# A change to a kernel

A Trainium2 kernel in raw Bass. Each change is traced through the code before it is run; then its result is given, and at the end why.

## The inputs

From the reference program:

~~~python
D_MODEL = 1024
BATCH = 1
SEQ = 256
DEPTH = 1
DEC_BATCH = 8
DEC_SEQ = 1
PAST_LEN = 1024
PAGE_SIZE = 128
N_HEADS_A = 8
HEAD_DIM_A = 64
MOBA_BLOCK = 256
MOBA_TOPK = 3
N_HEADS_B = 4
HEAD_DIM_B = 64
V_DIM_B = 2 * HEAD_DIM_B
WIDTH_A = N_HEADS_A * HEAD_DIM_A
WIDTH_B = N_HEADS_B * 2 * HEAD_DIM_B
D_IN = 3 * WIDTH_A + 3 * WIDTH_B + 2 * D_MODEL
D_FF = 2816
N_MOD = 9
Q_BLOCK = 128
RMS_EPS = 1e-6
kernel_name = "hybrid_moba_diffattn_macaron_step"
~~~

The reference program's inputs, by name, type and shape:

~~~text
x_prompt: float32 [1, 256, 1024]
x_sample: float32 [8, 1, 1024]
cache_k_moba: float32 [1, 80, 128, 8, 64]
cache_v_moba: float32 [1, 80, 128, 8, 64]
cache_k_diff: float32 [1, 80, 128, 4, 128]
cache_v_diff: float32 [1, 80, 128, 4, 128]
page_table: int32 [8, 8]
c_prompt: float32 [1, 1024]
c_sample: float32 [8, 1024]
w_ada: float32 [1, 1024, 9216]
b_ada: float32 [1, 9216]
norm_ffn1: float32 [1, 1024]
ffn1_w_gate: float32 [1, 1024, 2816]
ffn1_w_up: float32 [1, 1024, 2816]
ffn1_w_down: float32 [1, 2816, 1024]
norm_mix: float32 [1, 1024]
w_in: float32 [1, 1024, 5120]
qn_moba: float32 [1, 64]
kn_moba: float32 [1, 64]
qn_diff: float32 [1, 64]
kn_diff: float32 [1, 64]
lambda_q1: float32 [1, 64]
lambda_k1: float32 [1, 64]
lambda_q2: float32 [1, 64]
lambda_k2: float32 [1, 64]
subln_diff: float32 [1, 128]
w_branch_moba: float32 [1, 512, 1024]
w_branch_diff: float32 [1, 512, 1024]
w_out: float32 [1, 1024, 1024]
norm_ffn2: float32 [1, 1024]
ffn2_w_gate: float32 [1, 1024, 2816]
ffn2_w_up: float32 [1, 1024, 2816]
ffn2_w_down: float32 [1, 2816, 1024]
~~~

## The kernel

This version passes the check below. Parts that the changes do not touch are left out, as marked.

~~~python
from contextlib import ExitStack
import numpy as np
import concourse.bass as bass
from concourse import mybir
F32 = mybir.dt.float32
F32R = mybir.dt.float32r
I32 = mybir.dt.int32
ALU = mybir.AluOpType
ACT = mybir.ActivationFunctionType
AX = mybir.AxisListType
P = 128
D = 1024
KC = D // P
TP = 256
TS = 8
T = TP + TS
FF = 2816
FC = FF // P
NPAIR = FC // 2
NMOD = 9
PAST = 1024
PAGE = 128
NPG = PAST // PAGE
NPHYS = 80
EPS = 1e-6
LAM_INIT = 0.2
UNIT = 2048
SLOTS = 4
ADAC = NMOD * D // 512
KVS = 2
RW = 152
BIG = 1e30
W_FF1, W_DN1 = 0, 22
W_QKV, W_GATE, W_BR, W_OUT = 34, 46, 54, 58
W_FF2, W_DN2 = 62, 84
ADA_PRO = 4
def stream_plan():
    plan = []
    ada = lambda c: [("ada", c, 0), ("ada", c, 1)]
    for c in range(ADA_PRO):
        plan += ada(c)
    for i in range(NPAIR):
        plan += [("w", W_FF1 + 2 * i)] + ada(ADA_PRO + i) + [("w", W_FF1 + 2 * i + 1)]
    for i in range(2):
        plan += [("w", W_DN1 + 6 * i + u) for u in range(6)] + ada(ADA_PRO + NPAIR + i)
    plan += [("w", W_QKV + u) for u in range(6)] + ada(ADAC - 1)
    plan += [("w", n) for n in range(W_QKV + 6, W_DN2 + 12)]
    return plan
PLAN = stream_plan()
POS = {key: i for i, key in enumerate(PLAN)}
def slot_of(key):
    return POS[key] % SLOTS
def landed(key):
    return 16 * (POS[key] // SLOTS + 1)
CW = {}
def _columns():
    at = 0
    for name, w in (("ident", 128), ("blockdiag", 128), ("ones", 128), ("half", 2), ("sel9", 9), ("sel8", 8),
                    ("negslope", 1), ("pageslope", 8), ("coef1", 1), ("coeflam", 1), ("rowA", 1), ("tri", 16),
                    ("dist", 384), ("distrow", 128), ("maskA", 512), ("maskB", 512)):
        CW[name] = (at, w)
        at += w
    return at
NCONST = _columns()
def slope_of_row(j):
    return 2.0 ** -(j + 1) if j < 8 else 2.0 ** (-2.0 * ((j - 8) // 2 + 1))
def constants():
    c = np.zeros((P, NCONST), np.float32)
    def put(name, a):
        c[:, CW[name][0]:CW[name][0] + CW[name][1]] = a
    p = np.arange(P)
    put("ident", np.eye(P))
    put("blockdiag", p[:, None] // 64 == p[None] // 64)
    put("ones", 1.0)
    put("half", np.stack([p < 64, p >= 64], 1))
    put("sel9", (p[:, None] % 32) == np.arange(9)[None])
    put("sel8", (p[:, None] // 16) == np.arange(8)[None])
    slope = np.array([slope_of_row(r % 16) for r in p])
    put("negslope", -slope[:, None])
    put("pageslope", slope[:, None] * 128.0 * np.arange(8)[None])
    isb1 = ((p % 16) >= 8) & (p % 2 == 1)
    put("coef1", (~isb1)[:, None])
    put("coeflam", isb1[:, None])
    put("rowA", ((p % 16) < 8)[:, None])
    n = np.arange(4)
    put("tri", np.broadcast_to((n[None, :] < n[:, None]).reshape(1, 16), (P, 16)))
    k = np.arange(256)
# ... lines 88 to 97 left out
class Chain:
    def __init__(self, eng, sem):
        self.eng, self.sem, self.base, self.n = eng, sem, 0, 0
    def link(self, ins):
        ins.then_inc(self.sem, 1)
        self.n += 1
        self.eng.wait_ge(self.sem, self.base + self.n)
    def enter(self, i, first, per):
        self.base, self.n, self.per = self.n + (i - first) * per, 0, per
        self.at = self.base
    def leave(self, before, count):
        assert self.n == self.per
        self.base, self.n = 0, before + count * self.per
def build(nc, A, O):
    ctx = ExitStack()
    with ctx:
        at = [((nc.sbuf_base + 31) // 32) * 32]
        end = nc.sbuf_usable_end
        def place(name, shape, dt=F32, where=None):
            size = int(np.prod(shape[1:])) * 4
            where = where if where is not None else at
            h = nc.alloc_sbuf_tensor_at(name, shape, dt, offset=where[0])
            where[0] = (where[0] + size + 31) // 32 * 32
            assert where[0] <= end, (name, where[0], end)
            return h
        def sem(name):
            return ctx.enter_context(nc.semaphore(name))
# ... lines 125 to 153 left out
        kv = [[place(f"kv{a}{s}", [P, 4, 512], where=r) for s in range(KVS)] for a in "AB"]
        qT = place("qT", [P, KC, T], where=r)
        kT = place("kT", [P, KC, T], where=r)
        vtok = place("vtok", [P, 2, D], where=r)
        vtoks = place("vtoks", [TS, D], where=r)
        gT = place("gT", [P, 2 * KC, T], where=r)
        stat = place("stat", [P, 64], where=r)
        sall = place("sall", [P, NPG, RW], where=r)
        area = r[0]
        r = [area]
        vT = place("vT", [P, 2, T], where=r)
        kst = place("kst", [P, 2, 256], where=r)
        ksts = place("ksts", [TS, 256], where=r)
        sqb = place("sqb", [P, 2, T], where=r)
        r = [area]
        kTs = [[place(f"kTs{a}{s}", [P, 512], where=r) for s in range(2)] for a in "AB"]
        r = [area]
        prob = place("prob", [P, PAST], where=r)
        b0 = place("b0", [P, P], where=r)
        ecur = place("ecur", [P, P], where=r)
# ... lines 174 to 177 left out
        om = place("om", [P, 2, 512], where=r)
        r = [pts_at]
        pts = [place(f"pts{h}", [P, 384], where=r) for h in range(2)]
        qblk = place("qblk", [P, P], where=r)
        ncur = place("ncur", [P, 1], where=r)
        ev0 = place("ev0", [P, P], where=r)
        r = [area]
        osq = place("osq", [P, 4, T], where=r)
        bank = ctx.enter_context(nc.psum_tensor("bank", [P, 8, 512], F32))
        def C(name, lo=0, hi=None):
            a, w = CW[name]
            return const[:, a + lo:a + (w if hi is None else hi)]
        ident = C("ident")
# ... lines 191 to 203 left out
        s_lamsum, s_lamexp = sem("lambda_sums"), sem("lambda_exp")
        s_proj, s_nsum, s_nvar, s_nrstd, s_qk = sem("proj_out"), sem("head_squares_summed"), sem("head_variance"), sem("head_rstd"), sem("qk_ready")
        s_turn, s_tok, s_rowout = sem("kv_turned"), sem("kv_tokens_ready"), sem("kv_rows_stored")
        s_qblk, s_kTp = sem("q_blocks_ready"), [sem(f"k_turned{a}") for a in "AB"]
        s_kv = [[sem(f"kv_landed{a}{s}") for s in range(KVS)] for a in "AB"]
        s_kTs, s_kS = [sem(f"k_turned_ready{a}") for a in "AB"], [sem(f"k_scored{a}") for a in "AB"]
        s_red = sem("scores_ready")
        s_sig, s_sigend = sem("gate_out"), sem("last_gates_ready")
        s_ecur, s_cur = sem("current_products"), sem("current_scores")
        s_lT, s_logit, s_prob, s_pscaled, s_diag = sem("scores_turned"), sem("logits_ready"), sem("probs_ready"), sem("probs_scaled"), sem("diag_ready")
        s_dps, s_dcur = sem("current_weights_psum"), sem("current_weights_ready")
        s_pT, s_pTs = sem("probs_turned"), sem("probs_turned_ready")
        s_pv, s_pvd, s_om, s_ext = sem("v_used"), sem("sample_out"), sem("sample_masked"), sem("sample_extracted")
# ... lines 217 to 222 left out
        s_vch, s_ach = sem("vector_steps"), sem("scalar_steps")
# ... lines 224 to 227 left out
        def km(w):
            return w[0].rearrange("(k p) n -> p k n", p=P)
        def ff_block(w, i):
            return km(w)[:, :, bass.ds(i * 256, 256)]
        def fixed_block(n):
# ... lines 233 to 245 left out
            return km(A["w_out"])[:, :, c:c + 256], KC, 256
        def half_view(tensor, key, t):
            n = key[1]
            nk, w = (KC, 256) if W_FF1 <= n < W_DN1 or W_FF2 <= n < W_DN2 else fixed_block(n)[1:]
            return tensor[:, 0:nk * w].rearrange("p (k n) -> p k n", k=nk)[:, :, t * w // 2:(t + 1) * w // 2]
        def half_done(n, t):
            return 2 * n + t + 1
        CACHE_K = (A["cache_k_moba"][0].rearrange("n t h d -> n t (h d)"), A["cache_k_diff"][0].rearrange("n t h d -> n t (h d)"))
        CACHE_V = (A["cache_v_moba"][0].rearrange("n t h d -> n t (h d)"), A["cache_v_diff"][0].rearrange("n t h d -> n t (h d)"))
        def load_half(eng, ab, cache, s, half, use):
            for q in range(4):
                g = 4 * half + q
                page = eng.value_load(A["page_table"][s:s + 1, g:g + 1], min_val=0, max_val=NPHYS - 1)
                eng.dma_start(kv[ab][use % KVS][:, q, :], cache[bass.ds(page, 1)].rearrange("a t d -> (a t) d")).then_inc(s_kv[ab][use % KVS], 16)
        def kv_landed(use):
            return 64 * (use // KVS + 1)
        def kv_load(eng, ab, use):
            s, half = divmod(use % 16, 2)
            prev = use - KVS
            if 0 <= prev < 16:
                eng.wait_ge(s_kTs[ab], 4 * prev + 4)
            elif prev >= 16:
                eng.wait_ge(s_pv, 2 * (prev - 16) + ab + 1)
            load_half(eng, ab, (CACHE_K if use < 16 else CACHE_V)[ab], s, half, use)
        def turned_page(eng, ab, s, g, copy):
            eng.wait_ge(s_kTp[ab], NPG * s + g + 1)
            if NPG * s + g >= 2:
                eng.wait_ge(s_kS[ab], NPG * s + g - 1)
            copy(kTs[ab][g % 2][:, :], bank[:, 2 + 2 * (g % 2) + ab, :]).then_inc(s_kTs[ab], 1)
        def gate(eng, s, func):
            eng.wait_ge(s_gemm, half_done(W_GATE + s, 1))
            b = 2 if s == 7 else 0
            nc.scalar.activation(gT[:, 2 * s:2 * s + 2, :], bank[:, b:b + 2, 0:T], func).then_inc(s_sig, 1)
        @block.sync
        def _(sp):
            def slot_free(key, shift=0):
                if POS[key] < SLOTS:
                    return
                prev = PLAN[POS[key] - SLOTS]
                if prev[0] == "ada":
                    sp.wait_ge(s_ada, prev[1] + 1 + shift)
                else:
                    sp.wait_ge(s_lo, half_done(prev[1], 1) + 2 * shift)
            def load_ada(c, half, key, shift=0):
                slot_free(key, shift)
                src = A["w_ada"][0].rearrange("(k p) n -> p k n", p=P)[:, 4 * half:4 * half + 4, bass.ds(c * 512, 512)]
                s = slot_of(key)
                sp.dma_start(raw[s][:, :].rearrange("p (k n) -> p k n", k=4), src).then_inc(s_raw[s], 16)
            def load_w(n):
                src, nk, w = fixed_block(n)
                slot_free(("w", n))
                s = slot_of(("w", n))
                sp.dma_start(raw[s][:, 0:nk * w].rearrange("p (k n) -> p k n", k=nk), src).then_inc(s_raw[s], 16)
            def load_ff(w, i, key, shift=0):
                slot_free(key, shift)
                s = slot_of(key)
                sp.dma_start(raw[s][:, :].rearrange("p (k n) -> p k n", k=KC), ff_block(w, i)).then_inc(s_raw[s], 16)
# ... lines 303 to 305 left out
            def ff1_step(i, first, rate):
                d = i - first if rate else 0
                load_ff(gate_w[0], i, ("w", W_FF1 + 2 * first), 2 * d)
                load_ada(ADA_PRO + i, 0, ("ada", ADA_PRO + first, 0), d)
                load_ada(ADA_PRO + i, 1, ("ada", ADA_PRO + first, 1), d)
                load_ff(up_w[0], i, ("w", W_FF1 + 2 * first + 1), 2 * d)
# ... lines 312 to 341 left out
            def ff2_pair(i, key_pair, d):
                load_ff(gate_w[1], i, ("w", W_FF2 + 2 * key_pair), 2 * d)
                load_ff(up_w[1], i, ("w", W_FF2 + 2 * key_pair + 1), 2 * d)
# ... lines 345 to 384 left out
        def _(a):
# ... lines 386 to 389 left out
            def hi(n, t, key=None, d=0):
                key = key or ("w", n)
                s = slot_of(key)
                a.wait_ge(s_raw[s], landed(key) + 16 * d)
                if not (isinstance(n, int) and n < 2):
                    recut = isinstance(n, int) and n in (W_BR, W_BR + 1, W_OUT, W_OUT + 1)
                    a.wait_ge(s_gemm, half_done(n, 1 if recut else t) - 4)
                nc.scalar.activation(half_view(whi[key[1] % 2], key, t), half_view(raw[s], key, t), ACT.Copy).then_inc(s_hi, 1)
            def ada_row(c):
                a.wait_ge(s_ada, c + 1)
                if not (isinstance(c, int) and c == 0):
                    a.wait_ge(s_sel, c)
                nc.scalar.activation(adarow[:, :], bank[:, 4, :], ACT.Copy).then_inc(s_adarow, 1)
            def squares(cb, ready, count):
                a.wait_ge(ready, count)
                nc.scalar.activation(work[:, 2 * cb:2 * cb + 2, :], x[:, 2 * cb:2 * cb + 2, :], ACT.Square).then_inc(s_sq, 1)
            def root(ap, ready, count, done):
                a.wait_ge(ready, count)
                nc.scalar.activation(ap, ap, ACT.Sqrt).then_inc(done, 1)
            def norm_hi(t):
                sh = 3 * t * KC
                for c in range(KC):
                    a.wait_ge(s_h, KC * t + c + 1)
                    nc.scalar.activation(hhi[:, c, 0:TP], work[:, c, 0:TP], ACT.Identity, bias=mod[:, sh + c, 0:1]).then_inc(s_hhi, 1)
            def silu(i, base, pairs):
                a.wait_ge(s_gemm, half_done(base + 2 * i, 1))
                if not (isinstance(i, int) and i + pairs == 0):
                    a.wait_ge(s_act, pairs + i)
                nc.scalar.activation(sil[:, :, :], bank[:, 0:2, 0:T], ACT.Silu).then_inc(s_sil, 1)
            def act_hi(i, pairs):
                a.wait_ge(s_act, pairs + i + 1)
                nc.scalar.activation(ahi[:, bass.ds(2 * i, 2), :], act[:, :, :], ACT.Copy).then_inc(s_ahi, 1)
            def ff_turn(i, base, pairs, key_i, d, ada):
                k = lambda u: ("w", base + 2 * key_i + u)
                hi(base + 2 * i + 1, 1, k(1), d)
                silu(i, base, pairs)
                if ada:
                    ada_row(ADA_PRO + i)
                hi(base + 2 * i + 2, 0, k(2), d)
                hi(base + 2 * i + 2, 1, k(2), d)
                hi(base + 2 * i + 3, 0, k(3), d)
                act_hi(i, pairs)
# ... lines 432 to 450 left out
            def y_out(cb):
                a.wait_ge(s_yT, cb + 1)
                nc.scalar.activation(yst[:, :, cb * 256:cb * 256 + 256], bank[:, 4, :].rearrange("p (a n) -> p a n", a=2), ACT.Copy).then_inc(s_ys, 1)
                nc.scalar.activation(ysts[:, cb * 256:cb * 256 + 256], bank[0:TS, 5, 0:256], ACT.Copy).then_inc(s_ys, 1)
            def down(first, ada):
                for m in range(3, 27 if ada else 24):
                    if ada and m == 17:
                        ada_row(ADA_PRO + NPAIR)
                    if not ada and m in (14, 20):
                        y_out((m - 14) // 6)
                    if ada and m in (11, 17, 23):
                        squares((m - 11) // 6, s_xup, (m - 11) // 6 + 1)
                    hi(first + m // 2, m % 2)
# ... lines 464 to 469 left out
            for u in range(12):
# ... lines 471 to 489 left out
                else:
                    if toks:
                        a.wait_ge(s_turn, toks)
                    nc.scalar.activation(vT[:, :, :], src, ACT.Copy).then_inc(s_proj, 1)
                if kind > 0:
                    toks += 1
            for s in range(TS):
# ... lines 497 to 499 left out
                elif s <= 6:
                    gate(a, s - 1, ACT.Sigmoid)
                for g in range(NPG):
                    turned_page(a, 0, s, g, lambda out, in_: nc.scalar.activation(out, in_, ACT.Copy))
                if s < 6:
                    hi(W_GATE + s + 1, 1)
                    hi(W_GATE + s + 2, 0)
# ... lines 507 to 513 left out
            gate(a, 7, ACT.Copy)
            a.wait_ge(s_logit, 1)
            nc.scalar.activation(prob[:, :], prob[:, :], ACT.Exp, bias=stat[:, 3:4], accum_out=stat[:, 4:5])
            nc.scalar.activation(stat[:, 5:6], ncur[:, :], ACT.Exp, bias=stat[:, 3:4]).then_inc(s_prob, 1)
            def prompt_exp(c):
                for h in range(2):
                    a.wait_ge(s_plog, 2 * c + h + 1)
                    o = 16 * h + 16
                    nc.scalar.activation(plog[h][:, 0:128], plog[h][:, 0:128], ACT.Exp, bias=stat[:, o + 3:o + 4], accum_out=stat[:, o + 5:o + 6])
                    nc.scalar.activation(plog[h][:, 128:384], plog[h][:, 128:384], ACT.Exp, bias=stat[:, o + 4:o + 5],
                                         accum_out=stat[:, o + 6:o + 7]).then_inc(s_pexp, 1)
            a.wait_ge(s_pT, 1)
            nc.scalar.activation(sall[:, :, 0:P], bank[:, 6:8, :].rearrange("p a (g r) -> p (a g) r", g=4), ACT.Copy).then_inc(s_pTs, 1)
            a.wait_ge(s_dps, 1)
            nc.scalar.activation(dcur[:, 0:P], bank[0:TS, 3, 0:P], ACT.Copy).then_inc(s_dcur, 1)
            npp = 0
            prompt_exp(0)
            for c in range(KC):
                for h in range(2 if c < 4 else 1):
                    npp += 1
                    a.wait_ge(s_ppT, npp)
                    if c:
                        a.wait_ge(s_po, c)
                    nc.scalar.activation(pts[h][:, :], bank[:, 6 + h, 0:384], ACT.Copy).then_inc(s_pps, 1)
                if c + 1 < KC:
                    prompt_exp(c + 1)
                a.wait_ge(s_po, c + 1)
                nc.scalar.activation(work[:, c, 0:TP], bank[:, 2, 0:TP], ACT.Copy).then_inc(s_pout, 1)
            a.wait_ge(s_samp, 1)
            a.wait_ge(s_pout, KC)
            nc.scalar.activation(osq[:, :, :], work[:, 4:8, :], ACT.Square).then_inc(s_osq, 1)
            nc.scalar.activation(hhi[:, 0:4, :], work[:, 0:4, :], ACT.Copy).then_inc(s_ohi, 1)
            nc.scalar.activation(gT[:, 12:16, :], gT[:, 12:16, :], ACT.Sigmoid).then_inc(s_sigend, 1)
            root(osq[:, :, :], s_ovar, 1, s_orstd)
            a.wait_ge(s_o, 1)
            nc.scalar.activation(hhi[:, 4:8, :], work[:, 4:8, :], ACT.Copy).then_inc(s_ohi, 1)
            for m in range(4, 10):
                hi(W_BR + m // 2, m % 2)
            a.wait_ge(s_mix, 1)
            nc.scalar.activation(ahi[:, 0:4, :], gT[:, 0:4, :], ACT.Copy).then_inc(s_ahi, 1)
            hi(W_OUT + 1, 0)
            hi(W_OUT + 1, 1)
            a.wait_ge(s_mix, 2)
            nc.scalar.activation(ahi[:, 4:8, :], gT[:, 4:8, :], ACT.Copy).then_inc(s_ahi, 1)
            for m in range(4, 11):
                if m in (6, 8, 10):
# ... lines 560 to 573 left out
        def _(v):
            ch = Chain(v, s_vch)
            dve = nc.vector
            def lo(n, t, key=None, d=0):
                key = key or ("w", n)
                s = slot_of(key)
                v.wait_ge(s_raw[s], landed(key) + 16 * d)
                v.wait_ge(s_hi, half_done(n, t))
                dve.tensor_tensor(half_view(wlo[key[1] % 2], key, t), half_view(raw[s], key, t), half_view(whi[key[1] % 2], key, t).bitcast(F32),
                                  ALU.subtract).then_inc(s_lo, 1)
            def mod_add(c):
                v.wait_ge(s_sel, c + 1)
                b = par[:, bass.ds(R_BADA + 4 * c, 4)].unsqueeze(2).broadcast_to([P, 4, 9])
                dve.tensor_tensor(mod[:, bass.ds(4 * c, 4), :], bank[:, 5, 0:36].rearrange("p (t m) -> p t m", t=4), b, ALU.add).then_inc(s_mod, 1)
            def coefficients(t, row):
                m0 = (3 * t + 1) * KC
                gain = par[:, row:row + KC].unsqueeze(2).broadcast_to([P, KC, 9])
                ch.link(dve.scalar_tensor_tensor(out=mod[:, m0:m0 + KC, :], in0=mod[:, m0:m0 + KC, :], scalar=1.0, in1=gain, op0=ALU.add, op1=ALU.mult))
            def variance(t):
                v.wait_ge(s_ssum, t + 1)
                ch.link(dve.tensor_scalar(rstd[:, 0, :], bank[:, 6, 0:T], 1.0 / D, EPS, ALU.mult, ALU.add))
                dve.reciprocal(rstd[:, 0, :], rstd[:, 0, :]).then_inc(s_var, 1)
# ... lines 596 to 604 left out
                def scaled(c):
                    dve.scalar_tensor_tensor(out=work[:, c, 0:TP], in0=x[:, c, 0:TP], scalar=mod[:, sc + c, 0:1], in1=rstd[:, 0, 0:TP],
                                             op0=ALU.mult, op1=ALU.mult).then_inc(s_h, 1)
# ... lines 608 to 615 left out
            def act_mul(i, base, pairs):
                v.wait_ge(s_sil, pairs + i + 1)
                v.wait_ge(s_gemm, half_done(base + 2 * i + 1, 1))
                dve.tensor_tensor(act[:, :, :], sil[:, :, :], bank[:, 2:4, 0:T], ALU.mult).then_inc(s_act, 1)
            def act_lo(i, ahis):
                v.wait_ge(s_ahi, ahis + i + 1)
                dve.tensor_tensor(alo[:, bass.ds(2 * i, 2), :], act[:, :, :], ahi[:, bass.ds(2 * i, 2), :].bitcast(F32), ALU.subtract).then_inc(s_alo, 1)
            def ff_turn(i, base, pairs, ahis, key_i, d, ada):
                k = lambda u: ("w", base + 2 * key_i + u)
                lo(base + 2 * i + 1, 1, k(1), d)
                lo(base + 2 * i + 2, 0, k(2), d)
                lo(base + 2 * i + 2, 1, k(2), d)
                lo(base + 2 * i + 3, 0, k(3), d)
                act_mul(i, base, pairs)
                act_lo(i, ahis)
                if ada:
                    mod_add(ADA_PRO + i)
            def x_update(b, m0, gate):
                g = gate * KC + m0
                if x_update.n:
                    v.wait_ge(s_xup, x_update.n)
                x_update.n += 1
                for t in range(2):
                    dve.scalar_tensor_tensor(out=x[:, m0 + t, 0:TP], in0=bank[:, b + t, 0:TP], scalar=mod[:, g + t, 0:1], in1=x[:, m0 + t, 0:TP],
                                             op0=ALU.mult, op1=ALU.add)
                ch.link(dve.tensor_tensor(tmps[:, :, :], bank[:, b:b + 2, TP:T], mod[:, g:g + 2, 1:9], ALU.mult))
                dve.tensor_tensor(x[:, m0:m0 + 2, TP:T], x[:, m0:m0 + 2, TP:T], tmps[:, :, :], ALU.add).then_inc(s_xup, 1)
# ... lines 643 to 651 left out
            dve.tensor_scalar(misc[:, 2:4], C("half"), misc[:, 0:1], None, ALU.mult).then_inc(s_par, 1)
# ... lines 653 to 698 left out
            def head_variance(u):
                v.wait_ge(s_nsum, nk)
                if nk > 1:
                    v.wait_ge(s_qk, nk - 1)
                ch.link(dve.tensor_scalar(rstd[:, :, :], bank[:, 6:8, 0:T], 1.0 / 64, EPS, ALU.mult, ALU.add))
                dve.reciprocal(rstd[:, :, :], rstd[:, :, :]).then_inc(s_nvar, 1)
            def head_norm(u):
                ab, kind, p = u // 6, u % 6 // 2, u % 2
                v.wait_ge(s_nrstd, nk)
                dst = (qT, kT)[kind][:, 4 * ab + 2 * p:4 * ab + 2 * p + 2, :]
                g = 8 + 2 * kind + ab
                dve.scalar_tensor_tensor(out=dst, in0=dst, scalar=misc[:, g:g + 1], in1=rstd[:, :, :], op0=ALU.mult, op1=ALU.mult).then_inc(s_qk, 1)
            def tokens(u):
                ab, kind, p = u // 6, u % 6 // 2, u % 2
                v.wait_ge(s_turn, tk)
                f0 = 512 * ab + 256 * p
                if kind == 1 and tk > 1:
                    v.wait_ge(s_rowout, 32 * (tk - 1))
                dst = kst[:, :, :] if kind == 1 else vtok[:, :, f0:f0 + 256]
                dsts = ksts[:, :] if kind == 1 else vtoks[:, f0:f0 + 256]
                dve.tensor_copy(dst, bank[:, 4, :].rearrange("p (a n) -> p a n", a=2)).then_inc(s_tok, 1)
                dve.tensor_copy(dsts, bank[0:TS, 5, 0:256]).then_inc(s_tok, 1)
# ... lines 721 to 737 left out
                if u == 8:
                    mod_add(ADAC - 1)
            v.wait_ge(s_qk, 8)
            qv = qblk[:, :].rearrange("p (s c h) -> p s c h", s=TS, h=2)
            for h in range(2):
                ins = dve.tensor_scalar(qv[:, :, :, h], qT[:, :, TP:T].rearrange("p c s -> p s c"), C("half", h, h + 1), None, ALU.mult)
            ins.then_inc(s_qblk, 1)
            v.wait_ge(s_turn, 8)
            prod = work[:, 0, 0:64].rearrange("p (c s) -> p c s", c=KC)
            ch.link(dve.tensor_tensor(prod, qT[:, :, TP:T], kT[:, :, TP:T], ALU.mult))
            for h in range(2):
                ins = dve.tensor_scalar(ev0[:, :].rearrange("p (s c h) -> p s c h", s=TS, h=2)[:, :, :, h], prod.rearrange("p c s -> p s c"), C("half", h, h + 1), None, ALU.mult)
            ins.then_inc(s_ecur, 1)
            v.wait_ge(s_mod, ADAC)
            coefficients(2, R_N3)
            ch.link(dve.tensor_scalar(mod[:, 8 * KC:9 * KC, :], mod[:, 8 * KC:9 * KC, :], 0.5, None, ALU.mult))
            v.wait_ge(s_cur, 1)
            dve.tensor_copy(ncur[:, :], bank[:, 7, 0:1]).then_inc(s_qblk, 1)
            def scores(s):
                v.wait_ge(s_kS[0], NPG * s + NPG)
                v.wait_ge(s_kS[1], NPG * s + NPG)
                dve.tensor_copy(sall[:, :, 16 * s:16 * s + 16], bank[:, 6 + s % 2, 0:P].rearrange("p (g j) -> p g j", g=NPG)).then_inc(s_red, 1)
            v.wait_ge(s_rowout, 16 * 16)
            for s in range(TS):
                for g in range(NPG):
                    turned_page(v, 1, s, g, dve.tensor_copy)
                    if g == 1 and s:
                        scores(s - 1)
                if s < 6:
                    lo(W_GATE + s + 1, 1)
                    lo(W_GATE + s + 2, 0)
                if s == 6:
                    lo(W_GATE + 7, 1)
            scores(TS - 1)
            ch.link(dve.tensor_scalar(b0[:, :], C("distrow"), C("negslope"), None, ALU.mult))
            v.wait_ge(s_lT, 1)
            blk = stat[:, 8:12]
            ch.link(dve.tensor_reduce(blk, bank[:, 4:6, :].rearrange("p a (b n) -> p (a b) n", n=256), AX.X, ALU.add))
            bm = blk.unsqueeze(1).broadcast_to([P, 4, 4])
            bn = blk.unsqueeze(2).broadcast_to([P, 4, 4])
            gt = stat[:, 16:32].rearrange("p (n m) -> p n m", n=4)
# ... lines 779 to 785 left out
            ch.link(dve.tensor_scalar(stat[:, 12:16], stat[:, 12:16], C("rowA"), None, ALU.mult))
            pen = stat[:, 12:16].unsqueeze(2).broadcast_to([P, 4, 2])
            ch.link(dve.tensor_tensor(stat[:, 48:56].rearrange("p (b g) -> p b g", b=4), C("pageslope").rearrange("p (b g) -> p b g", b=4), pen, ALU.add))
            for g in range(NPG):
                ins = dve.scalar_tensor_tensor(out=prob[:, 128 * g:128 * g + 128], in0=bank[:, 4 + g // 4, 128 * (g % 4):128 * (g % 4) + 128],
                                               scalar=stat[:, 48 + g:49 + g], in1=b0[:, :], op0=ALU.add, op1=ALU.add)
            ch.link(ins)
            ch.link(dve.tensor_reduce(stat[:, 2:3], prob[:, :], AX.X, ALU.max))
            ch.link(dve.tensor_tensor(stat[:, 2:3], stat[:, 2:3], ncur[:, :], ALU.max))
            dve.tensor_scalar(stat[:, 3:4], stat[:, 2:3], -1.0, None, ALU.mult).then_inc(s_logit, 1)
            lo(W_BR, 0)
            lo(W_BR, 1)
            v.wait_ge(s_prob, 1)
            ch.link(dve.tensor_tensor(stat[:, 6:7], stat[:, 4:5], stat[:, 5:6], ALU.add))
            ch.link(dve.reciprocal(stat[:, 6:7], stat[:, 6:7]))
            ch.link(dve.tensor_tensor(stat[:, 6:7], stat[:, 6:7], misc[:, 7:8], ALU.mult))
            dve.tensor_scalar(prob[:, :], prob[:, :], stat[:, 6:7], None, ALU.mult).then_inc(s_pscaled, 1)
            ch.link(dve.tensor_tensor(stat[:, 5:6], stat[:, 5:6], stat[:, 6:7], ALU.mult))
            dve.tensor_scalar(ecur[:, :], ident, stat[:, 5:6], None, ALU.mult).then_inc(s_diag, 1)
            ch.link(dve.memset(dcur[:, :], 0.0))
            dve.memset(sall[:, :, P:RW], 0.0).then_inc(s_diag, 1)
            lo(W_BR + 1, 0)
            lo(W_BR + 1, 1)
            def prompt_logits(c):
                for h in range(2):
                    j = 2 * c + h
                    v.wait_ge(s_psc, j + 1)
                    o = 16 * h + 16
                    if c:
                        v.wait_ge(s_ppT, min(2 * c, 8) + max(c - 4, 0))
                    ch.link(dve.scalar_tensor_tensor(out=plog[h][:, :], in0=C("dist"), scalar=-slope_of_row(j), in1=bank[:, h, 0:384], op0=ALU.mult, op1=ALU.add))
                    ch.link(dve.tensor_reduce(stat[:, o:o + 3], plog[h][:, :].rearrange("p (a n) -> p a n", n=128), AX.X, ALU.max))
                    ch.link(dve.tensor_tensor(stat[:, o + 1:o + 2], stat[:, o + 1:o + 2], stat[:, o + 2:o + 3], ALU.max))
                    dve.tensor_scalar(stat[:, o + 3:o + 5], stat[:, o:o + 2], -1.0, None, ALU.mult).then_inc(s_plog, 1)
            prompt_logits(0)
            for c in range(KC):
# ... lines 822 to 844 left out
            v.wait_ge(s_ext, TS)
            dve.tensor_copy(work[:, :, TP:T], bank[:, 3, 0:64].rearrange("p (c s) -> p c s", c=KC)).then_inc(s_samp, 1)
            v.wait_ge(s_pout, KC)
            v.wait_ge(s_ohi, 1)
# ... lines 849 to 857 left out
            for q in range(4):
# ... lines 859 to 871 left out
                else:
                    ch.link(ins)
                    ga = gT[:, 4 * half:4 * half + 4, :]
                    dve.tensor_tensor(ga, ga, g, ALU.add).then_inc(s_mix, 1)
            for half in range(2):
                v.wait_ge(s_ahi, NPAIR + half + 1)
# ... lines 878 to 896 left out
        def _(pe):
            mm = nc.tensor.matmul
            def product(b, slot, k, w, col, xh, xl, start, stop):
                wh = whi[slot][:, k * w + col:k * w + col + P]
                wl = wlo[slot][:, k * w + col:k * w + col + P]
                out = bank[:, b, 0:T]
                mm(out, wh, xh, start=start, stop=False)
                mm(out, wh, xl, start=False, stop=False)
                return mm(out, wl, xh, start=False, stop=stop)
            def block_half(b, n, parity, half, xh, xl, nk=KC, w=256, k0=0, first=True, last=True, chunks=None):
                pe.wait_ge(s_lo, half_done(n, half))
                per = w // P // 2
                for t in range(half * per, half * per + per):
                    for k in range(nk):
                        if chunks and t == 0:
                            pe.wait_ge(chunks[0], chunks[1](k))
                        ins = product(b + t, parity, k, w, t * P, xh[:, k0 + k, :], xl[:, k0 + k, :], first and k == 0, last and k == nk - 1)
                ins.then_inc(s_gemm, 1)
            def ada(c, key_c=None, d=0):
                key_c = c if key_c is None else key_c
                if not (isinstance(c, int) and c == 0):
                    pe.wait_ge(s_adarow, c)
                for half in range(2):
                    key = ("ada", key_c, half)
                    s = slot_of(key)
                    pe.wait_ge(s_raw[s], landed(key) + 16 * d)
                    for j in range(4):
                        ins = mm(bank[32 * j:32 * j + 32, 4, :], csilu[:, 4 * half + j, :], raw[s][:, 512 * j:512 * j + 512], start=(half == 0), stop=(half == 1))
                ins.then_inc(s_ada, 1)
            def ada_turn(c):
                pe.wait_ge(s_adarow, c + 1)
                if not (isinstance(c, int) and c == 0):
                    pe.wait_ge(s_mod, c)
                for t in range(4):
                    ins = mm(bank[:, 5, 9 * t:9 * t + 9], adarow[:, P * t:P * t + P], C("sel9"), start=True, stop=True)
                ins.then_inc(s_sel, 1)
            def norm_sum(t, cb):
                pe.wait_ge(s_sq, 4 * t + cb + 1)
                for c in (2 * cb, 2 * cb + 1):
                    ins = mm(bank[:, 6, 0:T], C("ones"), work[:, c, :], start=(c == 0), stop=(c == KC - 1))
                if cb == 3:
                    ins.then_inc(s_ssum, 1)
# ... lines 939 to 964 left out
            def ff_gate(i, n, pairs, chunks=None):
                if not (isinstance(i, int) and i + pairs == 0):
                    pe.wait_ge(s_sil, pairs + i)
                for t in range(2):
                    block_half(0, n, 0, t, hhi, hlo, chunks=chunks)
            def ff_up(i, n, pairs):
                if not (isinstance(i, int) and i + pairs == 0):
                    pe.wait_ge(s_act, pairs + i)
                for t in range(2):
                    block_half(2, n, 1, t, hhi, hlo)
            def ff1_turn(i, key_i, d, chunks=None):
                ff_gate(i, W_FF1 + 2 * i, 0, chunks)
                ada(ADA_PRO + i, ADA_PRO + key_i, d)
                ff_up(i, W_FF1 + 2 * i + 1, 0)
                ada_turn(ADA_PRO + i)
# ... lines 980 to 1012 left out
            def y_turn(cb):
                pe.wait_ge(s_xup, 8 + cb + 1)
                if cb:
                    pe.wait_ge(s_ys, 2 * cb)
                for t in range(2):
                    for tt in range(2):
                        nc.tensor.transpose(bank[:, 4, 256 * tt + P * t:256 * tt + P * t + P], x[:, 2 * cb + t, P * tt:P * tt + P], ident)
                    ins = nc.tensor.transpose(bank[0:TS, 5, P * t:P * t + P], x[:, 2 * cb + t, TP:T], ident)
                ins.then_inc(s_yT, 1)
            down(W_DN1, NPAIR, NPAIR, 0, True)
            nk = tk = 0
            for u in range(13):
# ... lines 1025 to 1033 left out
                if u > 0 and kind < 2:
                    pe.wait_ge(s_proj, w + 1)
                    if nk:
                        pe.wait_ge(s_nvar, nk)
                    for t in range(2):
                        ins = mm(bank[:, 6 + t, 0:T], C("blockdiag"), sqb[:, t, :], start=True, stop=True)
# ... lines 1040 to 1043 left out
                if u > 0 and kind > 0:
                    ab, p = w // 6, w % 2
                    if kind == 1:
                        pe.wait_ge(s_qk, nk)
                    else:
                        pe.wait_ge(s_proj, w + 1)
# ... lines 1050 to 1064 left out
                    ada_turn(ADAC - 1)
            pe.wait_ge(s_ecur, 1)
            mm(bank[:, 7, 0:1], ev0[:, :], C("ones", 0, 1), start=True, stop=True).then_inc(s_cur, 1)
            def page_turn(s, g):
                for ab in range(2):
                    use = 2 * s + g // 4
                    if g % 4 == 0:
                        pe.wait_ge(s_kv[ab][use % KVS], kv_landed(use))
                    if NPG * s + g >= 2:
                        pe.wait_ge(s_kTs[ab], NPG * s + g - 1)
                    b = 2 + 2 * (g % 2) + ab
                    for c in range(4):
                        ins = nc.tensor.transpose(bank[:, b, P * c:P * c + P], kv[ab][use % KVS][:, g % 4, P * c:P * c + P], ident)
                    ins.then_inc(s_kTp[ab], 1)
            def page_scores(s, g):
                if g == 0 and s >= 2:
                    pe.wait_ge(s_red, s - 1)
                for ab in range(2):
                    pe.wait_ge(s_kTs[ab], NPG * s + g + 1)
                    for c in range(4):
                        j = 2 * (4 * ab + c)
                        ins = mm(bank[:, 6 + s % 2, 16 * g + j:16 * g + j + 2], kTs[ab][g % 2][:, P * c:P * c + P], qblk[:, 16 * s + j:16 * s + j + 2],
                                 start=True, stop=True)
                    ins.then_inc(s_kS[ab], 1)
            def gate_block(s):
                if s == 0:
                    pe.wait_ge(s_proj, 12)
                else:
                    pe.wait_ge(s_sig, s if s < 7 else 6)
                for t in range(2):
                    block_half(2 if s == 7 else 0, W_GATE + s, (W_GATE + s) % 2, t, hhi, hlo)
            pe.wait_ge(s_qblk, 1)
            pe.wait_ge(s_cur, 1)
            pe.wait_ge(s_proj, 12)
            pe.wait_ge(s_tok, 16)
            for s in range(TS):
                if s == 0:
                    page_turn(s, 0)
                for g in range(NPG):
                    if g + 1 < NPG:
                        page_turn(s, g + 1)
                    if s == 1 and g == 0:
                        pe.wait_ge(s_qblk, 2)
                    page_scores(s, g)
                if s < 6:
                    gate_block(s)
                if s + 1 < TS:
                    page_turn(s + 1, 0)
            pe.wait_ge(s_red, TS)
            for g in range(NPG):
                ins = nc.tensor.transpose(bank[:, 4 + g // 4, P * (g % 4):P * (g % 4) + P], sall[:, g, 0:P], ident)
            ins.then_inc(s_lT, 1)
            gate_block(6)
            gate_block(7)
            def prompt_scores(c):
                for h in range(2):
                    r0, r1 = 64 * h, 64 * h + 64
                    mm(bank[:, h, 0:128], qT[r0:r1, c, 0:128], kT[r0:r1, c, 0:128], start=True, stop=True)
                    mm(bank[:, h, 128:384], qT[r0:r1, c, 128:256], kT[r0:r1, c, 0:256], start=True, stop=True).then_inc(s_psc, 1)
            pe.wait_ge(s_sig, 7)
            prompt_scores(0)
            pe.wait_ge(s_pscaled, 1)
            for g in range(NPG):
                ins = nc.tensor.transpose(bank[:, 6 + g // 4, P * (g % 4):P * (g % 4) + P], prob[:, P * g:P * g + P], ident)
            ins.then_inc(s_pT, 1)
            pe.wait_ge(s_diag, 2)
            pe.wait_ge(s_sig, TS)
            mm(bank[0:TS, 3, 0:P], C("sel8"), ecur[:, :], start=True, stop=True).then_inc(s_dps, 1)
            npp = 0
            pe.wait_ge(s_pTs, 1)
            pe.wait_ge(s_dcur, 1)
            for c in range(KC):
                if c:
                    pe.wait_ge(s_om, c)
                for half in range(2):
                    for ab in range(2):
                        use = 16 + 2 * c + half
                        pe.wait_ge(s_kv[ab][use % KVS], kv_landed(use))
                        r0 = 16 * c + 8 * ab
                        for q in range(4):
# ... lines 1145 to 1210 left out
OUTS = [("y_prompt", (1, TP, D)), ("y_sample", (TS, 1, D)),
# ... lines 1212 to 1215 left out
DIRECT = ["x_prompt", "x_sample", "cache_k_moba", "cache_v_moba", "cache_k_diff", "cache_v_diff", "page_table", "w_ada",
          "ffn1_w_gate", "ffn1_w_up", "ffn1_w_down", "w_in", "w_branch_moba", "w_branch_diff", "w_out",
          "ffn2_w_gate", "ffn2_w_up", "ffn2_w_down"]
def kernel(**inputs):
# ... lines 1220 to 1231 left out
    A = {k: nc.dram_tensor(f"in_{k}", a.shape, mybir.dt.from_np(a.dtype), kind="ExternalInput").ap() for k, a in arrays.items()}
    O = {k: nc.dram_tensor(f"out_{k}", s, F32, kind="ExternalOutput").ap() for k, s in OUTS}
# ... lines 1234 to 1237 left out
~~~

## The check

Each version is built for the chip and then run in the instruction-level simulator with its race detector on. The run must end, and the outputs must be finite and agree with the reference within bounds. A version can fail by a data race, a semaphore race, a deadlock, NaN or inf, wrong values, a read of memory that it has not written, or a refusal by the build. The simulator fills memory that was never written with NaN and refuses most reads of bytes that still belong to an earlier tile. The race detector takes semaphore waits and drains, with what follows from them, as order. Queue order serves between TensorE's matmuls and transposes, except in the row-tile case below; on another engine it does not order a compute instruction's write after an earlier compute instruction's read, whatever the distance. It also counts as data races, when nothing orders them, two engines on one PSUM bank and 32-partition quadrant, reads included; two matmuls from different row tiles of one tiling mode into one bank and quadrant; and two Pool instructions in which different Q7 cores both read or both write the same 16 partitions, the cores being counted from each operand's start partition. A wait on an engine's compute instruction covers its earlier compute instructions. Most reads of SBUF or PSUM bytes last written under another tensor's name are refused, padding included.

## Change 1, to the kernel above

~~~diff
--- before.py
+++ after.py
@@ -55,7 +55,7 @@
 CW = {}
 def _columns():
     at = 0
-    for name, w in (("ident", 128), ("blockdiag", 128), ("ones", 128), ("half", 2), ("sel9", 9), ("sel8", 8),
+    for name, w in (("ident", 128), ("blockdiag", 128), ("ones", 128), ("half", 2), ("sel9", 9), ("sel8", 8), ("perm", 128),
                     ("negslope", 1), ("pageslope", 8), ("coef1", 1), ("coeflam", 1), ("rowA", 1), ("tri", 16),
                     ("dist", 384), ("distrow", 128), ("maskA", 512), ("maskB", 512)):
         CW[name] = (at, w)
@@ -74,14 +74,16 @@
     put("ones", 1.0)
     put("half", np.stack([p < 64, p >= 64], 1))
     put("sel9", (p[:, None] % 32) == np.arange(9)[None])
-    put("sel8", (p[:, None] // 16) == np.arange(8)[None])
-    slope = np.array([slope_of_row(r % 16) for r in p])
+    row_s, row_j = p % 32 // 4, 8 * (p % 4 // 2) + 2 * (p // 32) + p % 2
+    put("sel8", row_s[:, None] == np.arange(8)[None])
+    put("perm", (16 * row_s + row_j)[:, None] == p[None])
+    slope = np.array([slope_of_row(j) for j in row_j])
     put("negslope", -slope[:, None])
     put("pageslope", slope[:, None] * 128.0 * np.arange(8)[None])
-    isb1 = ((p % 16) >= 8) & (p % 2 == 1)
+    isb1 = (row_j >= 8) & (p % 2 == 1)
     put("coef1", (~isb1)[:, None])
     put("coeflam", isb1[:, None])
-    put("rowA", ((p % 16) < 8)[:, None])
+    put("rowA", (row_j < 8)[:, None])
     n = np.arange(4)
     put("tri", np.broadcast_to((n[None, :] < n[:, None]).reshape(1, 16), (P, 16)))
     k = np.arange(256)
@@ -158,8 +160,10 @@
         vtoks = place("vtoks", [TS, D], where=r)
         gT = place("gT", [P, 2 * KC, T], where=r)
         stat = place("stat", [P, 64], where=r)
+        sall_at = r[0]
         sall = place("sall", [P, NPG, RW], where=r)
         area = r[0]
+        qpad = [place(f"qpad{s}", [P, KC, 64], where=[sall_at + s * KC * 64 * 4]) for s in range(2)]
         r = [area]
         vT = place("vT", [P, 2, T], where=r)
         kst = place("kst", [P, 2, 256], where=r)
@@ -178,7 +182,6 @@
         om = place("om", [P, 2, 512], where=r)
         r = [pts_at]
         pts = [place(f"pts{h}", [P, 384], where=r) for h in range(2)]
-        qblk = place("qblk", [P, P], where=r)
         ncur = place("ncur", [P, 1], where=r)
         ev0 = place("ev0", [P, P], where=r)
         r = [area]
@@ -204,13 +207,13 @@
         s_lamsum, s_lamexp = sem("lambda_sums"), sem("lambda_exp")
         s_proj, s_nsum, s_nvar, s_nrstd, s_qk = sem("proj_out"), sem("head_squares_summed"), sem("head_variance"), sem("head_rstd"), sem("qk_ready")
         s_turn, s_tok, s_rowout = sem("kv_turned"), sem("kv_tokens_ready"), sem("kv_rows_stored")
-        s_qblk, s_kTp = sem("q_blocks_ready"), [sem(f"k_turned{a}") for a in "AB"]
+        s_qpad, s_kTp = sem("q_padded"), [sem(f"k_turned{a}") for a in "AB"]
         s_kv = [[sem(f"kv_landed{a}{s}") for s in range(KVS)] for a in "AB"]
         s_kTs, s_kS = [sem(f"k_turned_ready{a}") for a in "AB"], [sem(f"k_scored{a}") for a in "AB"]
-        s_red = sem("scores_ready")
+        s_ncur = sem("own_scores_ready")
         s_sig, s_sigend = sem("gate_out"), sem("last_gates_ready")
         s_ecur, s_cur = sem("current_products"), sem("current_scores")
-        s_lT, s_logit, s_prob, s_pscaled, s_diag = sem("scores_turned"), sem("logits_ready"), sem("probs_ready"), sem("probs_scaled"), sem("diag_ready")
+        s_logit, s_prob, s_pscaled, s_diag = sem("logits_ready"), sem("probs_ready"), sem("probs_scaled"), sem("diag_ready")
         s_dps, s_dcur = sem("current_weights_psum"), sem("current_weights_ready")
         s_pT, s_pTs = sem("probs_turned"), sem("probs_turned_ready")
         s_pv, s_pvd, s_om, s_ext = sem("v_used"), sem("sample_out"), sem("sample_masked"), sem("sample_extracted")
@@ -267,7 +270,9 @@
             elif prev >= 16:
                 eng.wait_ge(s_pv, 2 * (prev - 16) + ab + 1)
             load_half(eng, ab, (CACHE_K if use < 16 else CACHE_V)[ab], s, half, use)
-        def turned_page(eng, ab, s, g, copy):
+        def chunk_of(ab, g):
+            return (g + 2 * ab) % 4
+        def turned_chunk(eng, ab, s, g, copy):
             eng.wait_ge(s_kTp[ab], NPG * s + g + 1)
             if NPG * s + g >= 2:
                 eng.wait_ge(s_kS[ab], NPG * s + g - 1)
@@ -500,7 +505,7 @@
                 elif s <= 6:
                     gate(a, s - 1, ACT.Sigmoid)
                 for g in range(NPG):
-                    turned_page(a, 0, s, g, lambda out, in_: nc.scalar.activation(out, in_, ACT.Copy))
+                    turned_chunk(a, 0, s, g, lambda out, in_: nc.scalar.activation(out, in_, ACT.Copy))
                 if s < 6:
                     hi(W_GATE + s + 1, 1)
                     hi(W_GATE + s + 2, 0)
@@ -738,41 +743,47 @@
                 if u == 8:
                     mod_add(ADAC - 1)
             v.wait_ge(s_qk, 8)
-            qv = qblk[:, :].rearrange("p (s c h) -> p s c h", s=TS, h=2)
-            for h in range(2):
-                ins = dve.tensor_scalar(qv[:, :, :, h], qT[:, :, TP:T].rearrange("p c s -> p s c"), C("half", h, h + 1), None, ALU.mult)
-            ins.then_inc(s_qblk, 1)
+            for buf in range(2):
+                ins = dve.memset(qpad[buf][:, :, :], 0.0)
+            ch.link(ins)
+            def pad_q(s):
+                if s >= 2:
+                    for ab in range(2):
+                        v.wait_ge(s_kS[ab], NPG * (s - 1))
+                for h in range(2):
+                    ins = dve.tensor_scalar(qpad[s % 2][:, :, 30 + h], qT[:, :, TP + s], C("half", h, h + 1), None, ALU.mult)
+                ins.then_inc(s_qpad, 1)
+            pad_q(0)
+            pad_q(1)
             v.wait_ge(s_turn, 8)
             prod = work[:, 0, 0:64].rearrange("p (c s) -> p c s", c=KC)
             ch.link(dve.tensor_tensor(prod, qT[:, :, TP:T], kT[:, :, TP:T], ALU.mult))
-            for h in range(2):
-                ins = dve.tensor_scalar(ev0[:, :].rearrange("p (s c h) -> p s c h", s=TS, h=2)[:, :, :, h], prod.rearrange("p c s -> p s c"), C("half", h, h + 1), None, ALU.mult)
+            for ab in range(2):
+                for h in range(2):
+                    ins = dve.tensor_scalar(ev0[:, :].rearrange("p (m s a h) -> p m s a h", m=4, s=TS, a=2)[:, :, :, ab, h], prod[:, 4 * ab:4 * ab + 4, :],
+                                            C("half", h, h + 1), None, ALU.mult)
             ins.then_inc(s_ecur, 1)
             v.wait_ge(s_mod, ADAC)
             coefficients(2, R_N3)
             ch.link(dve.tensor_scalar(mod[:, 8 * KC:9 * KC, :], mod[:, 8 * KC:9 * KC, :], 0.5, None, ALU.mult))
             v.wait_ge(s_cur, 1)
-            dve.tensor_copy(ncur[:, :], bank[:, 7, 0:1]).then_inc(s_qblk, 1)
-            def scores(s):
-                v.wait_ge(s_kS[0], NPG * s + NPG)
-                v.wait_ge(s_kS[1], NPG * s + NPG)
-                dve.tensor_copy(sall[:, :, 16 * s:16 * s + 16], bank[:, 6 + s % 2, 0:P].rearrange("p (g j) -> p g j", g=NPG)).then_inc(s_red, 1)
+            dve.tensor_copy(ncur[:, :], bank[:, 7, 0:1]).then_inc(s_ncur, 1)
             v.wait_ge(s_rowout, 16 * 16)
             for s in range(TS):
                 for g in range(NPG):
-                    turned_page(v, 1, s, g, dve.tensor_copy)
-                    if g == 1 and s:
-                        scores(s - 1)
+                    turned_chunk(v, 1, s, g, dve.tensor_copy)
+                    if g == 2 and 1 <= s < TS - 1:
+                        pad_q(s + 1)
                 if s < 6:
                     lo(W_GATE + s + 1, 1)
                     lo(W_GATE + s + 2, 0)
                 if s == 6:
                     lo(W_GATE + 7, 1)
-            scores(TS - 1)
             ch.link(dve.tensor_scalar(b0[:, :], C("distrow"), C("negslope"), None, ALU.mult))
-            v.wait_ge(s_lT, 1)
+            for ab in range(2):
+                v.wait_ge(s_kS[ab], NPG * TS)
             blk = stat[:, 8:12]
-            ch.link(dve.tensor_reduce(blk, bank[:, 4:6, :].rearrange("p a (b n) -> p (a b) n", n=256), AX.X, ALU.add))
+            ch.link(dve.tensor_reduce(blk, bank[:, 6:8, :].rearrange("p a (b n) -> p (a b) n", n=256), AX.X, ALU.add))
             bm = blk.unsqueeze(1).broadcast_to([P, 4, 4])
             bn = blk.unsqueeze(2).broadcast_to([P, 4, 4])
             gt = stat[:, 16:32].rearrange("p (n m) -> p n m", n=4)
@@ -787,7 +798,7 @@
             pen = stat[:, 12:16].unsqueeze(2).broadcast_to([P, 4, 2])
             ch.link(dve.tensor_tensor(stat[:, 48:56].rearrange("p (b g) -> p b g", b=4), C("pageslope").rearrange("p (b g) -> p b g", b=4), pen, ALU.add))
             for g in range(NPG):
-                ins = dve.scalar_tensor_tensor(out=prob[:, 128 * g:128 * g + 128], in0=bank[:, 4 + g // 4, 128 * (g % 4):128 * (g % 4) + 128],
+                ins = dve.scalar_tensor_tensor(out=prob[:, 128 * g:128 * g + 128], in0=bank[:, 6 + g // 4, 128 * (g % 4):128 * (g % 4) + 128],
                                                scalar=stat[:, 48 + g:49 + g], in1=b0[:, :], op0=ALU.add, op1=ALU.add)
             ch.link(ins)
             ch.link(dve.tensor_reduce(stat[:, 2:3], prob[:, :], AX.X, ALU.max))
@@ -801,7 +812,7 @@
             ch.link(dve.tensor_tensor(stat[:, 6:7], stat[:, 6:7], misc[:, 7:8], ALU.mult))
             dve.tensor_scalar(prob[:, :], prob[:, :], stat[:, 6:7], None, ALU.mult).then_inc(s_pscaled, 1)
             ch.link(dve.tensor_tensor(stat[:, 5:6], stat[:, 5:6], stat[:, 6:7], ALU.mult))
-            dve.tensor_scalar(ecur[:, :], ident, stat[:, 5:6], None, ALU.mult).then_inc(s_diag, 1)
+            dve.tensor_scalar(ecur[:, :], C("perm"), stat[:, 5:6], None, ALU.mult).then_inc(s_diag, 1)
             ch.link(dve.memset(dcur[:, :], 0.0))
             dve.memset(sall[:, :, P:RW], 0.0).then_inc(s_diag, 1)
             lo(W_BR + 1, 0)
@@ -1065,27 +1076,26 @@
                     ada_turn(ADAC - 1)
             pe.wait_ge(s_ecur, 1)
             mm(bank[:, 7, 0:1], ev0[:, :], C("ones", 0, 1), start=True, stop=True).then_inc(s_cur, 1)
-            def page_turn(s, g):
+            def chunk_turn(s, g):
                 for ab in range(2):
                     use = 2 * s + g // 4
+                    m = chunk_of(ab, g)
                     if g % 4 == 0:
                         pe.wait_ge(s_kv[ab][use % KVS], kv_landed(use))
                     if NPG * s + g >= 2:
                         pe.wait_ge(s_kTs[ab], NPG * s + g - 1)
                     b = 2 + 2 * (g % 2) + ab
-                    for c in range(4):
-                        ins = nc.tensor.transpose(bank[:, b, P * c:P * c + P], kv[ab][use % KVS][:, g % 4, P * c:P * c + P], ident)
+                    for q in range(4):
+                        ins = nc.tensor.transpose(bank[:, b, P * q:P * q + P], kv[ab][use % KVS][:, q, P * m:P * m + P], ident)
                     ins.then_inc(s_kTp[ab], 1)
-            def page_scores(s, g):
-                if g == 0 and s >= 2:
-                    pe.wait_ge(s_red, s - 1)
+            def chunk_scores(s, g):
+                pe.wait_ge(s_qpad, s + 1)
                 for ab in range(2):
+                    m = chunk_of(ab, g)
+                    at_ = 30 - (4 * s + 2 * ab)
                     pe.wait_ge(s_kTs[ab], NPG * s + g + 1)
-                    for c in range(4):
-                        j = 2 * (4 * ab + c)
-                        ins = mm(bank[:, 6 + s % 2, 16 * g + j:16 * g + j + 2], kTs[ab][g % 2][:, P * c:P * c + P], qblk[:, 16 * s + j:16 * s + j + 2],
-                                 start=True, stop=True)
-                    ins.then_inc(s_kS[ab], 1)
+                    mm(bank[32 * m:32 * m + 32, 6 + g // 4, :], qpad[s % 2][:, 4 * ab + m, at_:at_ + 32], kTs[ab][g % 2][:, :],
+                       start=(s == 0 and g % 4 < 2), stop=(s == TS - 1 and g % 4 >= 2)).then_inc(s_kS[ab], 1)
             def gate_block(s):
                 if s == 0:
                     pe.wait_ge(s_proj, 12)
@@ -1093,27 +1103,23 @@
                     pe.wait_ge(s_sig, s if s < 7 else 6)
                 for t in range(2):
                     block_half(2 if s == 7 else 0, W_GATE + s, (W_GATE + s) % 2, t, hhi, hlo)
-            pe.wait_ge(s_qblk, 1)
-            pe.wait_ge(s_cur, 1)
             pe.wait_ge(s_proj, 12)
             pe.wait_ge(s_tok, 16)
+            pe.wait_ge(s_nvar, nk)
+            chunk_turn(0, 0)
+            chunk_turn(0, 1)
+            pe.wait_ge(s_ncur, 1)
             for s in range(TS):
-                if s == 0:
-                    page_turn(s, 0)
-                for g in range(NPG):
-                    if g + 1 < NPG:
-                        page_turn(s, g + 1)
-                    if s == 1 and g == 0:
-                        pe.wait_ge(s_qblk, 2)
-                    page_scores(s, g)
+                for g in range(0, NPG, 2):
+                    for ahead in (g + 2, g + 3):
+                        if ahead < NPG:
+                            chunk_turn(s, ahead)
+                        elif s + 1 < TS:
+                            chunk_turn(s + 1, ahead - NPG)
+                    chunk_scores(s, g)
+                    chunk_scores(s, g + 1)
                 if s < 6:
                     gate_block(s)
-                if s + 1 < TS:
-                    page_turn(s + 1, 0)
-            pe.wait_ge(s_red, TS)
-            for g in range(NPG):
-                ins = nc.tensor.transpose(bank[:, 4 + g // 4, P * (g % 4):P * (g % 4) + P], sall[:, g, 0:P], ident)
-            ins.then_inc(s_lT, 1)
             gate_block(6)
             gate_block(7)
             def prompt_scores(c):
@@ -1125,7 +1131,7 @@
             prompt_scores(0)
             pe.wait_ge(s_pscaled, 1)
             for g in range(NPG):
-                ins = nc.tensor.transpose(bank[:, 6 + g // 4, P * (g % 4):P * (g % 4) + P], prob[:, P * g:P * g + P], ident)
+                ins = mm(bank[:, 6 + g // 4, P * (g % 4):P * (g % 4) + P], prob[:, P * g:P * g + P], C("perm"), start=True, stop=True)
             ins.then_inc(s_pT, 1)
             pe.wait_ge(s_diag, 2)
             pe.wait_ge(s_sig, TS)
~~~

### Trace

1. Hunks in order.
 - `CW`/`constants`: new `perm` (128 columns); `sel8`, slopes, `isb1` and `rowA` are re-indexed through `row_s`, `row_j`.
 - Placement: `qpad[0..1]` go over `sall`; `qblk` is gone, so `ncur` and `ev0` move 512 bytes down.
 - Semaphores: `s_qpad` and `s_ncur` are new; `s_qblk`, `s_red` and `s_lT` are removed.
 - `turned_chunk` replaces `turned_page` with the same waits; `chunk_of` is added.
 - Vector: memsets and `pad_q`, new `ev0` layout, `scores` removed, final wait on `s_kS`, banks 6 and 7 read instead of 4 and 5.
 - `ecur` takes `perm`.
 - PE: `chunk_turn`, `chunk_scores` (banks 6, 7), new loop, removal of the `sall` transposes, and `perm` matmuls in place of the `prob` transposes.

2. Row order. The window is `at_ = 30 - (4 * s + 2 * ab)`. For s=0, ab=0 it is columns 30..61; for s=3, ab=1 it is 16..47; for s=7, ab=1 it is 0..31. All are within 64. Columns 30 and 31 land at rows 4s+2ab+h of quadrant m. `row_s = p % 32 // 4` gives s, and `row_j` gives 8ab+2m+h, which is head 2(4ab+m)+h. `ev0`'s `(m s a h)` view has the same order, and both operand shapes are [P,4,8]. `perm` maps new row p to 16·row_s+row_j, so `mm(prob, perm)` restores the old columns, and `ecur` does the same for the diagonal. The indexing agrees.

3. Accumulation. Could a later start wipe another group? At s=0, g=0 starts m=0 (A) and m=2 (B); g=1 starts m=1 and m=3. At g=2, A adds to m=2 and B to m=0; g=3 adds to m=3 and m=1. g=4..7 repeat this in bank 7. The Trainium skill's PSUM page says `first_mm` clears only the bank × the quadrants written, so each region is cleared once. The zero columns of the window add zero to the other rows. Output is 32×512 fp32, one bank, at partitions 32m, like the `ada` form.

4. Who writes `qpad` before PE reads it? Memsets to both buffers, `ch.link(ins)` on the second (which covers the first), then columns 30 and 31 from `pad_q`. PE has `pe.wait_ge(s_qpad, s + 1)`. For reuse, `pad_q(2)` runs at s=1, g=2 and waits `s_kS` ≥ 8; `pad_q(7)` at s=6 waits ≥ 48, which is samples 0..5 scored, including sample 5, the last user of buffer 1. Size is 2·2048 = 4096 bytes, against `sall`'s 8·152·4 = 4864. Later all of `sall` is rewritten, columns 0..127 by Scalar after `s_pT` and 128..151 by the Vector memset, before its readers. `sall` itself gives no fault.

5. Deadlock question on the pipeline. PE issues turns 0, 1, then turns 2, 3, scores 0, 1, then turns 4, 5, scores 2, 3. Turn 2 needs `s_kTs` ≥ 1, turn 3 needs ≥ 2; copies 0 and 1 need no score. Copy 2 needs `s_kS` ≥ 1, supplied by score 0, which needs only copy 0. Turns 62 and 63 need copies 60 and 61, which need scores 58 and 59, already issued. The turns ahead into s+1 wait for `kv_landed(use)`; its load waits 4·prev+4 copies of the use two back, and those copies come earlier. It progresses.

6. Waits removed on PE before the first turns: `s_qblk` 1 and `s_cur` 1. Turn 0 writes banks 2 and 3, turn 1 banks 4 and 5. `s_proj` 12 covers the projection reads, and `s_tok` 16 covers Vector's reads of banks 4 and 5, with `mod_add(ADAC - 1)` at u=8 before the last tokens. Banks 6 and 7 are guarded by `s_nvar` and then `s_ncur`, the latter incremented by the read of `bank[:, 7, 0:1]`. The lines of Scalar's s=0 entry are left out, and no verdict rests on them.

7. Waits that went with `scores(TS - 1)` on Vector. It held `v.wait_ge(s_kS[0], NPG * s + NPG)` and the same for `s_kS[1]`, both 64 at s=7, ahead of the write to `b0`. The new order after the loop is:
 `ch.link(dve.tensor_scalar(b0[:, :], C("distrow"), C("negslope"), None, ALU.mult))`
 followed by `for ab in range(2): v.wait_ge(s_kS[ab], NPG * TS)`.
 So what bytes does `b0` occupy? With `r = [area]`, `prob` takes area..area+4096 and `b0` area+4096..area+4608. `kTs` also starts at `area`, with a outer and s inner: A0 at +0, A1 at +2048, B0 at +4096, B1 at +6144. `b0` therefore covers the first 128 columns of `kTs[1][0]`.

8. Who still reads `kTs[1][0]`? Its last user is s=7, g=6, count G=62, buffer 62 % 2 = 0. `chunk_scores(7, 6)` reads all 512 columns as the moving operand and raises `s_kS[1]` to 63. Vector's last waits before `b0` are those of `turned_chunk(v, 1, 7, 7, ...)`: `s_kTp[1]` ≥ 64 and `s_kS[1]` ≥ 8·7+7−1 = 62. Does `s_kTp[1]` = 64 imply score 62? On PE the last trip g=4 issues `chunk_turn(7, 6)` and `chunk_turn(7, 7)`, then scores 60 and 61; at g=6 no turn remains, and scores 62 and 63 follow. Turn 63 precedes score 62, so no. Nor do 62 completed scores include G=62. At s=7 no `lo` and no `pad_q` intervene.

9. Could some other edge order them? Score 62 waits `s_kTs[1]` ≥ 63, Vector's copy 62, which puts it after that copy but not before `b0`. PE and Vector are separate engines joined only by semaphores, and the waits to 64 stand after the write. The PE read of `kTs[1][0]` and the Vector write of `b0` are unordered in both directions.

10. Remaining places. `prob`, `blk` and the banks 6/7 reads stand after the 64 waits. `gate_block(7)` writes banks 2 and 3 after scores that waited `s_kTs` 64. The `perm` matmuls rewrite banks 6 and 7 after `s_pscaled`, behind Vector's reads. The move of `ncur` depends on `pts_at`, whose line is left out.

11. Weighing: layout, accumulation and pipeline hold. The removed `scores(TS - 1)` took the guard from `b0`, which lies on a live K buffer. That conflict lacks an order on every schedule, so the forecast is a data race report; a wrong or refused read would be only a timing-dependent consequence.

Verdict before the run: it fails with a data race (chance of passing: 4 in 100).

### Result

The version failed with a data race.

~~~text
RaceCondition: Single-core race (core 0)
WRITE(b0_101) without proper synchronization with prior op WRITE(kTsB0_98) which is DVE instruction #357, but this WRITE is only synchronized with DVE instructions through #356.
Prior Instruction I-6922 : DVE TensorCopy wait:S[k_scoredB]>=61 out=[dt.float32@kTsB0_98_set:[[512, 128], [1, 512]]] in=[dt.float32@bank_set+1536:[[4096, 128], [1, 512]]]  update:S[k_turned_readyB]++1
Current Instruction I-6926 : DVE TensorScalarPtr out=[dt.float32@b0_101_set:[[128, 128], [1, 128]]] in=[dt.float32@const_49_set+943:[[2095, 128], [1, 128]], dt.float32@const_49_set+531:[[2095, 128], [1, 1]]] op0=AluOpType.mult reverse0=False op1=AluOpType.bypass reverse1=False apply_transpose=False is_tensor_scalar_addr=False is_scalar_tensor_tensor=False is_tensor_tensor_scan=False negate_second_output=False  update:S[vector_steps]++1
~~~

## Trying a fix

Step 7 found it: b0 is written ahead of the waits to 64. The message's I-6926 is that write. It names kTsB0's writer, I-6922 (k_scoredB>=61, so s=7, g=6), beside step 8's reader; waiting first for score 62 orders both.

~~~diff
--- before.py
+++ after.py
@@ -780,7 +780,7 @@
                 if s == 6:
                     lo(W_GATE + 7, 1)
-            ch.link(dve.tensor_scalar(b0[:, :], C("distrow"), C("negslope"), None, ALU.mult))
             for ab in range(2):
                 v.wait_ge(s_kS[ab], NPG * TS)
+            ch.link(dve.tensor_scalar(b0[:, :], C("distrow"), C("negslope"), None, ALU.mult))
             blk = stat[:, 8:12]
             ch.link(dve.tensor_reduce(blk, bank[:, 6:8, :].rearrange("p a (b n) -> p (a b) n", n=256), AX.X, ALU.add))
~~~

Score 62 on k_scoredB follows a wait for copy 62, so the wait to 64 orders b0 after both the copy and the PE read. No count or placement changes, and the scores need nothing from b0, so no deadlock arises. The remaining risk is a fault hidden behind this one, likeliest where qpad covers earlier buffers or ncur and ev0 moved; the printed lines show none there. Chance of passing: 88 in 100.

The patched version passed the check.

The run confirms for the simulator, not for a chip, that no second fault was hidden behind the first. The patch cures the fault: the moved waits order both the earlier copy and the PE read ahead of `b0`. It gives up the overlap of the `b0` step with the last scores, on the A side too, whose count that write does not need. The printed lines show no other place to mend.

## Why change 1 failed

The deciding rule comes from the check, which takes semaphore waits and drains, with what follows from them, as order. On an engine other than TensorE, queue order does not by itself protect a compute instruction's write over bytes that an earlier compute instruction used, and no queue order joins two engines. Before the change, `scores(TS - 1)` supplied that wait ahead of `b0`. A chip is exposed through the read by TensorE: the Trainium skill's architecture page calls unsynced concurrent access a real hazard. Wrong keys could reach the last scores; not run.

The trace in hindsight. The forecast was right, through steps 7 and 8. The trace paired TensorE's read by score 62 with the write; the message pairs Vector's own copy 62 with it. Both hang on the same missing wait, and the run stopped at the second. The patched version passes, so the doubts about row order, accumulation, pipeline and `qpad` reuse are settled for the simulator. Step 6 rested partly on left-out lines, and step 10 left `pts_at` open; the pass shows no fault at either place. Step 5 is inexact where it says that score 0 needs only copy 0: it also waits for `s_qpad`, and on PE it stands behind the wait for `s_ncur` and behind turn 3, which needs copy 1. Vector raises `s_ncur` and the first two counts of `s_qpad` before its copies, copies 0 and 1 need no score, and each later `pad_q` waits only for scores of earlier samples, so the conclusion of step 5 stands.

To carry over. When a change removes or moves waits that also guarded reused bytes, check for each overlapping buffer that the waits before the first later write, with what follows from them, cover the last read and the last write of the old bytes. A correct wait placed one instruction after the write does not protect it.
